# A change to a kernel

A Trainium2 kernel in Tile for eight cores. Each change is traced through the code before it is run; then its result is given, and at the end why.

## The inputs

From the reference program:

~~~python
D_MODEL = 2048
BATCH = 1
SEQ = 256
DEPTH = 1
CHUNK = 64
Q_BLOCK = 128
N_BRANCH = 3
D_RNN = D_MODEL // 2
N_RNN_BLOCKS = 8
RNN_BLOCK = D_RNN // N_RNN_BLOCKS
CONV_WIDTH = 4
LRU_C = 8.0
N_HEADS = 8
HEAD_DIM = 128
D_ATTN = N_HEADS * HEAD_DIM
D_POOL = D_MODEL // 2
POOL_WINDOWS = (2, 4, 8, 16)
N_POOL_GROUPS = 4
POOL_GROUP = D_POOL // N_POOL_GROUPS
D_FF = ((-(-8 * D_MODEL // 3) + 255) // 256) * 256
NORM_EPS = 1e-6
IN_SIZES = (D_RNN, D_RNN, D_ATTN, D_ATTN, D_ATTN, N_HEADS, D_POOL, N_BRANCH * D_MODEL)
D_IN = D_RNN * 2 + D_ATTN * 3 + N_HEADS + D_POOL + N_BRANCH * D_MODEL
kernel_name = "hybrid_rglru_fox_pool_block"
_drawn_inputs = setup_float32
def setup_float32(seed: int = 0) -> dict:
    key = jax.random.key(0)
    ks = jax.random.split(key, 24)
    f32 = jnp.float32
    nrm = lambda k, shape, s: jax.random.normal(k, shape, f32) * s
    a8 = jax.random.uniform(ks[10], (DEPTH, D_RNN), f32, 0.9, 0.999)
    a = a8 ** (1.0 / LRU_C)
    lru_lambda = jnp.log(a) - jnp.log1p(-a)
    return {
        "x": jax.random.normal(ks[0], (BATCH, SEQ, D_MODEL), f32),
        "g_mix": 1.0 + nrm(ks[1], (DEPTH, D_MODEL), 0.05),
        "w_in": nrm(ks[2], (DEPTH, D_MODEL, D_IN), D_MODEL ** -0.5),
        "b_forget": jax.random.uniform(ks[3], (DEPTH, N_HEADS), f32, 1.0, 4.0),
        "conv_w": nrm(ks[4], (DEPTH, CONV_WIDTH, D_RNN), CONV_WIDTH ** -0.5),
        "conv_b": nrm(ks[5], (DEPTH, D_RNN), 0.02),
        "w_rg": nrm(ks[6], (DEPTH, N_RNN_BLOCKS, RNN_BLOCK, RNN_BLOCK), RNN_BLOCK ** -0.5),
        "b_rg": nrm(ks[7], (DEPTH, D_RNN), 0.02),
        "w_ig": nrm(ks[8], (DEPTH, N_RNN_BLOCKS, RNN_BLOCK, RNN_BLOCK), RNN_BLOCK ** -0.5),
        "b_ig": nrm(ks[9], (DEPTH, D_RNN), 0.02),
        "lru_lambda": lru_lambda,
        "w_pool": nrm(ks[11], (DEPTH, N_POOL_GROUPS, POOL_GROUP, POOL_GROUP), POOL_GROUP ** -0.5),
        "pool_scale": 1.0 + nrm(ks[12], (DEPTH, D_POOL), 0.1),
        "w_branch_rnn": nrm(ks[13], (DEPTH, D_RNN, D_MODEL), D_RNN ** -0.5),
        "w_branch_attn": nrm(ks[14], (DEPTH, D_ATTN, D_MODEL), D_ATTN ** -0.5),
        "w_branch_pool": nrm(ks[15], (DEPTH, D_POOL, D_MODEL), D_POOL ** -0.5),
        "w_out": nrm(ks[16], (DEPTH, D_MODEL, D_MODEL), D_MODEL ** -0.5),
        "g_ffn": 1.0 + nrm(ks[17], (DEPTH, D_MODEL), 0.05),
        "w_ffn_in": nrm(ks[18], (DEPTH, D_MODEL, 2 * D_FF), D_MODEL ** -0.5),
        "w_ffn_out": nrm(ks[19], (DEPTH, D_FF, D_MODEL), D_FF ** -0.5),
        "g_final": 1.0 + nrm(ks[20], (D_MODEL,), 0.05),
    }
def setup_float32(seed=0):
    import zlib
    import numpy as np
    out = dict(_drawn_inputs(seed))
    spreads = {}
    factors = {'b_rg': 63.911, 'b_ig': 40.289}
    for name, (base, spread) in spreads.items():
        noise = np.random.default_rng([zlib.crc32(name.encode()), seed]).standard_normal(out[name].shape)
        drawn = base * np.exp(spread * noise) if base else spread * noise
        out[name] = __import__('jax').numpy.asarray(drawn.astype(out[name].dtype))
    for name, factor in factors.items():
        out[name] = (out[name] * factor).astype(out[name].dtype)
    return out
def setup_inputs():
    return {k: jnp.asarray(v).astype(jnp.bfloat16) for k, v in setup_float32(0).items()}
~~~

## The kernel

This version passes the check below. Parts that the changes do not touch are left out, as marked.

~~~python
import concourse.bass as bass
from concourse import mybir
BF = mybir.dt.bfloat16
F32 = mybir.dt.float32
ALU = mybir.AluOpType
AF = mybir.ActivationFunctionType
AX = mybir.AxisListType
ENG = mybir.EngineType
CORES = ("core_a", "core_b", "hbm")
D, S, FF = 2048, 256, 5632
FPC = FF // 8
# ... lines 12 to 19 stand in the diff
        "conv_w": (None, None, CORES),
        "conv_b": (None, CORES),
        "w_rg": (None, CORES, None, None),
        "b_rg": (None, CORES),
        "w_ig": (None, CORES, None, None),
        "b_ig": (None, CORES),
        "lru_lambda": (None, CORES),
        "w_pool": (None, ("core_a", "core_b"), None, "hbm"),
        "pool_scale": (None, CORES),
        "w_branch_rnn": (None, None, CORES),
        "w_branch_attn": (None, None, CORES),
        "w_branch_pool": (None, None, CORES),
        "w_out": (None, None, CORES),
        "g_ffn": (None, CORES),
        "w_ffn_out": (None, CORES, None),
    }
def kernel(tc, ins, outs):
    nc = tc.nc
    out = outs[0]
    pid_sp = nc.sync.partition_id()
    pid_dve = nc.vector.partition_id()
    from contextlib import ExitStack
    with ExitStack() as es:
        sb = es.enter_context(tc.sbuf_pool(name="sb", bufs=1))
        wk = es.enter_context(tc.sbuf_pool(name="wk", bufs=3))
        ps = es.enter_context(tc.psum_pool(name="ps", bufs=5))
        pq = es.enter_context(tc.psum_pool(name="pq", bufs=3))
        def PS(shape, name, dt=F32):
            return ps.tile(shape, dt, name=name, tag="mm")
        def PQ(shape, name, dt=F32):
# ... lines 50 to 73 stand in the diff
            big.append(i)
        x = ins["x"][0].rearrange("(h p) d -> p h d", p=128)
# ... lines 76 to 137 stand in the diff
        maskn = st([128, 128], BF, "maskn")
        nc.gpsimd.memset(maskn[:], 0.0)
        nc.gpsimd.affine_select(out=maskn[:], in_=maskn[:], pattern=[[-1, 128]], compare_op=ALU.is_ge,
                                fill=-1e30, base=0, channel_multiplier=1)
        tmt = st([128, 256], F32, "tmt")
        nc.gpsimd.iota(tmt[:], pattern=[[1, 256]], base=0, channel_multiplier=-1, allow_small_or_imprecise_dtypes=True)
        tp1 = st([128, 256], F32, "tp1")
        nc.gpsimd.iota(tp1[:], pattern=[[1, 256]], base=1, channel_multiplier=0, allow_small_or_imprecise_dtypes=True)
        sp1 = st([128, 1], F32, "sp1")
        nc.gpsimd.iota(sp1[:], pattern=[[1, 1]], base=1, channel_multiplier=1, allow_small_or_imprecise_dtypes=True)
        wtab = st([128, 8], F32, "wtab")
        for g, w in enumerate((2.0, 4.0, 8.0, 16.0)):
            nc.gpsimd.memset(wtab[:, 2 * g:2 * g + 2], w)
        wsel = st([128, 1], F32, "wsel")
        nc.vector.tensor_copy(wsel[:], wtab[:, bass.ds(pid_dve, 1)])
        nwsel = st([128, 1], F32, "nwsel")
        nc.vector.tensor_scalar(out=nwsel[:], in0=wsel[:], scalar1=-1.0, scalar2=None, op0=ALU.mult)
# ... lines 155 to 159 left out
        nc.vector.scalar_tensor_tensor(out=band[:], in0=tmt[:], scalar=wsel[:], in1=band[:], op0=ALU.is_lt, op1=ALU.mult)
# ... lines 161 to 169 left out
        vp = PQ([128, NROW], "vp", BF)
        nc.tensor.transpose(vp[:], vec[:], identb[0:NROW, 0:NROW])
        cst = st([128, NROW], F32, "cst")
        nc.vector.tensor_copy(cst[:], vp[:])
        def cc1(i):
            return cst[:, i:i + 1]
# ... lines 176 to 178 left out
        nc.scalar.activation(tn(0), cc1(R_LAM), AF.Abs)
        nc.scalar.activation(tn(1), tn(0), AF.Exp, scale=-1.0)
        nc.vector.tensor_scalar(out=tn(2), in0=tn(1), scalar1=1.0, scalar2=None, op0=ALU.add)
        nc.scalar.activation(tn(3), tn(2), AF.Ln)
        nc.vector.tensor_scalar(out=tn(4), in0=tn(2), scalar1=-1.0, scalar2=None, op0=ALU.add)
        nc.vector.tensor_scalar(out=tn(5), in0=tn(4), scalar1=0.0, scalar2=None, op0=ALU.is_equal)
        nc.vector.tensor_tensor(out=tn(4), in0=tn(4), in1=tn(5), op=ALU.add)
        nc.vector.reciprocal(tn(4), tn(4))
        nc.vector.scalar_tensor_tensor(out=tn(3), in0=tn(3), scalar=tn(4), in1=tn(5), op0=ALU.mult, op1=ALU.add)
        nc.vector.tensor_tensor(out=tn(3), in0=tn(3), in1=tn(1), op=ALU.mult)
        nc.vector.tensor_scalar(out=tn(6), in0=cc1(R_LAM), scalar1=0.0, scalar2=None, op0=ALU.min)
        nc.vector.tensor_tensor(out=tn(6), in0=tn(6), in1=tn(3), op=ALU.subtract)
        nc.vector.tensor_scalar(out=tn(7), in0=tn(6), scalar1=4.0, scalar2=None, op0=ALU.mult)
        nc.vector.tensor_scalar(out=tn(8), in0=tn(6), scalar1=-2.0, scalar2=None, op0=ALU.mult)
# ... lines 193 to 240 stand in the diff
        nc.scalar.copy(rx[:, 3:], p_rx[:])
        u = st([128, S], F32, "u")
        nc.vector.tensor_scalar(out=u[:], in0=rx[:, 0:S], scalar1=cc1(R_CW), scalar2=cc1(R_CB), op0=ALU.mult, op1=ALU.add)
        for k in range(1, 4):
            nc.vector.scalar_tensor_tensor(out=u[:], in0=rx[:, k:k + S], scalar=cc1(R_CW + k), in1=u[:],
                                           op0=ALU.mult, op1=ALU.add)
        ub = st([128, S], BF, "ub")
        nc.vector.tensor_copy(ub[:], u[:])
        p_ry = proj(w_ry, 0, "p_ry")
        p_ri = PQ([128, 2, S], "p_ri")
        nc.tensor.matmul(p_ri[:, 0, :], wrg[:], ub[:], start=True, stop=True)
        nc.tensor.matmul(p_ri[:, 1, :], wig[:], ub[:], start=True, stop=True)
        tr = st([128, S], F32, "tr", "tmt")
        ti = st([128, S], F32, "ti", "tp1")
        nc.scalar.activation(tr[:], p_ri[:, 0, :], AF.Tanh, bias=hbr, scale=0.5)
        nc.scalar.activation(ti[:], p_ri[:, 1, :], AF.Tanh, bias=hbi, scale=0.5)
        aa = st([128, S], F32, "aa", "band")
        nc.scalar.activation(aa[:], tr[:], AF.Exp, bias=ls4, scale=ls4)
        th = st([128, S], F32, "th")
        nc.scalar.activation(th[:], tr[:], AF.Tanh, bias=lsm2, scale=lsm2)
        iu = st([128, S], F32, "iu")
        nc.vector.scalar_tensor_tensor(out=iu[:], in0=ti[:], scalar=1.0, in1=u[:], op0=ALU.add, op1=ALU.mult)
        nc.vector.tensor_scalar(out=th[:], in0=th[:], scalar1=2.0 ** -60, scalar2=None, op0=ALU.max)
        ry = st([128, S], F32, "ry")
        nc.scalar.copy(ry[:], p_ry[:])
        g1 = st([128, S], F32, "g1")
        nc.gpsimd.tensor_tensor(out=g1[:], in0=ry[:], in1=ry[:], op=ALU.mult)
        nc.gpsimd.tensor_scalar(out=g1[:], in0=g1[:], scalar1=0.044715, scalar2=1.0, op0=ALU.mult, op1=ALU.add)
# ... lines 269 to 274 stand in the diff
        nc.scalar.activation(l0[:], th[:], AF.Ln)
        nc.vector.scalar_tensor_tensor(out=l0[:], in0=l0[:], scalar=0.5, in1=l1[:], op0=ALU.mult, op1=ALU.subtract)
        nc.scalar.activation(l0[:], l0[:], AF.Exp)
# ... lines 278 to 296 stand in the diff
        nc.vector.tensor_scalar(out=fl[:], in0=p_f[:], scalar1=bf32[:], scalar2=None, op0=ALU.add)
        fa = st([128, 2], F32, "fa")
        nc.scalar.activation(fa[:], fl[:], AF.Abs)
        nc.scalar.activation(fa[:], fa[:], AF.Exp, scale=-1.0)
        nc.scalar.activation(fa[:], fa[:], AF.Ln, bias=1.0)
        nc.vector.tensor_scalar(out=fl[:], in0=fl[:], scalar1=-1.0, scalar2=0.0, op0=ALU.mult, op1=ALU.max)
        nc.vector.tensor_tensor(out=fl[:], in0=fl[:], in1=fa[:], op=ALU.add)
        nls = st([128, 2, 128], F32, "nls")
        for h in range(2):
# ... lines 306 to 316 stand in the diff
        for h in range(2):
            nk = h + 1
            sc = PQ([128, nk, 128], f"sc{h}")
            for kb in range(nk):
                nc.tensor.matmul(sc[:, kb, :], qT[:, h * 128:(h + 1) * 128], kT[:, kb * 128:(kb + 1) * 128], start=True, stop=False)
                for j in range(kb):
                    nc.tensor.matmul(sc[:, kb, :], nls[:, j, :], ones[:], start=False, stop=False)
                nc.tensor.matmul(sc[:, kb, :], nls[:, kb, :], tri[:], start=False, stop=(kb != h))
                if kb == h:
                    nc.tensor.matmul(sc[:, kb, :], identb[:], maskn[:], start=False, stop=True)
            nc.vector.tensor_reduce(out=mx[:, h:h + 1], in_=sc[:], axis=AX.XY, op=ALU.max, negate=True)
            pr = prob[:, h:h + nk, :]
# ... lines 329 to 496 stand in the diff
~~~

## The check

Each version is built for the chip and then run in the instruction-level simulator with its race detector on. The run must end, and the outputs must be finite and agree with the reference within bounds. A version can fail by a data race, a semaphore race, a deadlock, NaN or inf, wrong values, a read of memory that it has not written, or a refusal by the build. The simulator fills memory that was never written with NaN and refuses most reads of bytes that still belong to an earlier tile. Tile gives a tile its slot at its first write; tiles of one tag take their slots in the order in which the code first writes them, while other ready work may be reordered; a deadlock over slots is found when the kernel is built.

## Change 1, to the kernel above

~~~diff
--- before.py
+++ after.py
@@ -12,8 +12,8 @@
 KB = D // 128
 EPS = 1e-6
 OFF_RX, OFF_RY, OFF_Q, OFF_K, OFF_V, OFF_F, OFF_P, OFF_G = 0, 1024, 2048, 3072, 4096, 5120, 5128, 6152
-R_GMIX, R_CW, R_CB, R_BR, R_BI, R_LAM, R_PS, R_GF = 0, 16, 20, 21, 22, 23, 24, 25
-NROW = 27
+R_CW, R_CB, R_BR, R_BI, R_LAM, R_PS, R_GF = 0, 4, 5, 6, 7, 8, 9
+NROW = 11
 def input_shard_spec():
     return {
         "b_forget": (None, CORES),
@@ -50,24 +50,30 @@
             return pq.tile(shape, dt, name=name, tag="sm")
         def st(shape, dt, name, tag=None):
             return sb.tile(shape, dt, name=name, tag=tag or name)
+        es.enter_context(tc.manual_schedule(engines={ENG.PE}))
+        G4 = [(0, 64), (64, 64), (128, 64), (192, 64)]
+        GI = [(0, 64), (64, 64), (128, 128)]
+        GO = [(0, 128), (128, 64), (192, 64)]
         ysrc = [st([128, S], BF, f"ysrc{b}") for b in range(3)]
         yall = [st([128, 8, S], BF, f"yall{b}") for b in range(3)]
-        msrc = [st([128, 2, 128], BF, f"msrc{h}") for h in range(2)]
-        mall = [st([128, 8, 2, 128], BF, f"mall{h}") for h in range(2)]
-        XW = 129
-        xsrc = [st([128, XW], F32, f"xsrc{h}") for h in range(2)]
-        xall = [st([128, 8, XW], F32, f"xall{h}") for h in range(2)]
-        rsrc = st([128, 8, 2, 2, 16], BF, "rsrc")
-        rall = st([128, 8, 2, 2, 16], BF, "rall")
-        pall = [st([128, 8, 16, 16], BF, f"pall{h}") for h in range(2)]
-        fsrc = [st([128, 256], BF, f"fsrc{h}") for h in range(2)]
-        fall = [st([128, 8, 256], BF, f"fall{h}") for h in range(2)]
-        shared = yall + mall + xall + [rall] + pall + fall
-        xt = st([128, 2, D], BF, "xt", "xt")
+        msrc = [st([128, 2, n], BF, f"msrc{i}") for i, (t0, n) in enumerate(G4)]
+        mall = [st([128, 8, 2, n], BF, f"mall{i}") for i, (t0, n) in enumerate(G4)]
+        xsrc = [st([128, n + 1], F32, f"xsrc{i}") for i, (t0, n) in enumerate(G4)]
+        xall = [st([128, 8, n + 1], F32, f"xall{i}") for i, (t0, n) in enumerate(G4)]
+        rsrc = [st([128, 8, 2, n // 8], BF, f"rsrc{i}") for i, (t0, n) in enumerate(GO)]
+        rall = [st([128, 8, 2, n // 8], BF, f"rall{i}") for i, (t0, n) in enumerate(GO)]
+        pall = [st([128, 8, 16, n // 8], BF, f"pall{i}") for i, (t0, n) in enumerate(GO)]
+        fsrc = [st([n, 256], BF, f"fsrc{i}") for i, (t0, n) in enumerate(GO)]
+        fall = [st([n, 8, 256], BF, f"fall{i}") for i, (t0, n) in enumerate(GO)]
+        shared = yall + mall + xall + rall + pall + fall
+        xh = st([128, 2, 2, D], BF, "xh", "a1")
+        xt, hn = xh[:, 0], xh[:, 1]
         big = []
-        def load(t, src):
+        def load(t, src, pace=True):
             i = nc.sync.dma_start(out=t, in_=src)
-            if len(big) >= 7:
+            if not pace:
+                return
+            if len(big) >= 8:
                 tc.add_manual_dep(i.ins, big[-3].ins.name,
                                   mybir.DependencyInfo(mybir.DependencyClass.Sync, mybir.DependencyReason.DATA),
                                   reason="pace")
@@ -76,62 +82,101 @@
         for h in range(2):
             load(xt[:, h, :], x[:, h, :])
         w_in = ins["w_in"][0].rearrange("(k p) c -> p k c", p=128)
-        vec = st([NROW, 128], BF, "vec")
-        small = nc.gpsimd
-        small.dma_start(out=vec[R_GMIX:R_GMIX + 16, :], in_=ins["g_mix"][0].rearrange("(k p) -> k p", p=128))
-        small.dma_start(out=vec[R_CW:R_CW + 4, :], in_=ins["conv_w"][0])
-        for r, n in ((R_CB, "conv_b"), (R_BR, "b_rg"), (R_BI, "b_ig"), (R_LAM, "lru_lambda"), (R_PS, "pool_scale")):
-            small.dma_start(out=vec[r:r + 1, :], in_=ins[n][:])
-        small.dma_start(out=vec[R_GF:R_GF + 2, :], in_=ins["g_ffn"][0].rearrange("(k p) -> k p", p=128))
-        bfg = st([128, 1], BF, "bfg")
-        small.dma_start(out=bfg[:], in_=ins["b_forget"][0].partition_broadcast(128))
-        gfin = st([128, 256], BF, "gfin")
-        gf2 = ins["g_final"][:].rearrange("(k f) -> k f", k=8)
-        for k in range(8):
-            small.dma_start(out=gfin[k * 16:(k + 1) * 16, :], in_=gf2[k].partition_broadcast(16))
-        def w_cols(name, off, width, stride):
-            t = st([128, KB, width], BF, name)
+        gmv = st([16, 128], BF, "gmv")
+        nc.scalar.dma_start(out=gmv[:], in_=ins["g_mix"][0].rearrange("(k p) -> k p", p=128))
+        def w_cols(name, off, width, stride, t=None):
+            if t is None:
+                t = st([128, KB, width], BF, name)
             load(t[:], w_in[:, :, bass.ds(pid_sp * stride + off, width)])
             return t
         w_rx = w_cols("w_rx", OFF_RX, 128, 128)
+        vec = st([NROW, 128], BF, "vec")
+        load(vec[R_CW:R_CW + 4, :], ins["conv_w"][0], False)
+        for r, n in ((R_CB, "conv_b"), (R_BR, "b_rg"), (R_BI, "b_ig"), (R_LAM, "lru_lambda"), (R_PS, "pool_scale")):
+            load(vec[r:r + 1, :], ins[n][:], False)
+        load(vec[R_GF:R_GF + 2, :], ins["g_ffn"][0].rearrange("(k p) -> k p", p=128), False)
         wrg = st([128, 128], BF, "wrg")
         wig = st([128, 128], BF, "wig")
-        load(wrg[:], ins["w_rg"][0, 0])
-        load(wig[:], ins["w_ig"][0, 0])
+        load(wrg[:], ins["w_rg"][0, 0], False)
+        load(wig[:], ins["w_ig"][0, 0], False)
         w_ry = w_cols("w_ry", OFF_RY, 128, 128)
+        w_g = st([128, 3, KB, 256], BF, "w_g", "a2")
+        w_cols("", OFF_G, 256, 256, w_g[:, 0])
         w_k = w_cols("w_k", OFF_K, 128, 128)
         w_q = w_cols("w_q", OFF_Q, 128, 128)
         w_f = st([128, KB, 1], BF, "w_f")
-        load(w_f[:], w_in[:, :, bass.ds(pid_sp + OFF_F, 1)])
+        load(w_f[:], w_in[:, :, bass.ds(pid_sp + OFF_F, 1)], False)
+        bfg = st([128, 1], BF, "bfg")
+        load(bfg[:], ins["b_forget"][0].partition_broadcast(128), False)
         w_v = w_cols("w_v", OFF_V, 128, 128)
+        w_cols("", OFF_G + D, 256, 256, w_g[:, 1])
         w_p = st([128, KB, 256], BF, "w_p")
         load(w_p[:], w_in[:, :, bass.ds((pid_sp // 2) * 256 + OFF_P, 256)])
         w_pl = st([128, 2, 128], BF, "w_pl")
-        load(w_pl[:], ins["w_pool"][0, 0].rearrange("(k p) c -> p k c", p=128))
-        w_g = [w_cols(f"w_g{b}", OFF_G + b * D, 256, 256) for b in range(3)]
+        load(w_pl[:], ins["w_pool"][0, 0].rearrange("(k p) c -> p k c", p=128), False)
+        w_cols("", OFF_G + 2 * D, 256, 256, w_g[:, 2])
         wb = []
-        for n in ("w_branch_rnn", "w_branch_pool", "w_branch_attn"):
+        for n in ("w_branch_rnn", "w_branch_attn", "w_branch_pool"):
             t = st([128, 8, 256], BF, n)
             load(t[:], ins[n][0].rearrange("(k p) c -> p k c", p=128))
             wb.append(t)
         wo = st([128, KB, 256], BF, "wo")
-        load(wo[:], ins["w_out"][0].rearrange("(k p) c -> p k c", p=128))
+        wov = ins["w_out"][0].rearrange("(k p) c -> p k c", p=128)
+        for k in range(0, KB, 8):
+            load(wo[:, k:k + 8, :], wov[:, k:k + 8, :])
         xo = st([128, 2, 256], BF, "xo")
-        load(xo[:], x[:, :, bass.ds(pid_sp * 256, 256)])
-        w_fi = ins["w_ffn_in"][0].rearrange("(k p) c -> p k c", p=128)
+        load(xo[:], x[:, :, bass.ds(pid_sp * 256, 256)], False)
+        gfin = {}
+        def load_gfin(n):
+            t8 = n // 8
+            t = st([8 * t8, 256], BF, f"gfin{n}")
+            gf2 = ins["g_final"][:].rearrange("(k f) -> k f", k=8)
+            for k in range(8):
+                nc.gpsimd.dma_start(out=t[k * t8:(k + 1) * t8, :], in_=gf2[k].partition_broadcast(t8))
+            gfin[n] = t
+        onesq = st([128, 128], BF, "onesq")
+        nc.gpsimd.memset(onesq[:], 1.0)
+        onesb = onesq[:, 0:1]
+        identb = st([128, 128], BF, "identb")
+        nc.gpsimd.affine_select(out=identb[:], in_=onesq[:], pattern=[[-1, 128]], compare_op=ALU.is_equal,
+                                fill=0.0, base=0, channel_multiplier=1)
+        neghalf = st([128, 2], F32, "neghalf")
+        nc.gpsimd.memset(neghalf[:], -0.5)
         ones = st([128, 128], F32, "ones")
         nc.gpsimd.memset(ones[:], 1.0)
-        onesb = st([128, 1], BF, "onesb")
-        nc.gpsimd.memset(onesb[:], 1.0)
         ident = st([128, 128], F32, "ident")
         nc.gpsimd.affine_select(out=ident[:], in_=ones[:], pattern=[[-1, 128]], compare_op=ALU.is_equal,
                                 fill=0.0, base=0, channel_multiplier=1)
-        identb = st([128, 128], BF, "identb")
-        nc.vector.tensor_copy(identb[:], ident[:])
-        onesq = st([128, 128], BF, "onesq")
-        nc.gpsimd.memset(onesq[:], 1.0)
-        m16 = st([128, 16], F32, "m16")
-        nc.vector.tensor_reduce(out=m16[:], in_=ident[:].rearrange("p (k t) -> p t k", t=16), axis=AX.X, op=ALU.add)
+        vp = PQ([128, 16], "vp", BF)
+        nc.tensor.transpose(vp[:], gmv[:], identb[0:16, 0:16])
+        gmx = st([128, 16], F32, "gmx")
+        nc.vector.tensor_copy(gmx[:], vp[:])
+        ss = st([128, 4], F32, "ss")
+        junk = st([128, D], BF, "junk")
+        HD = D // 2
+        for h in range(2):
+            nc.scalar.activation(junk[:, 0:HD], xt[:, h, 0:HD], AF.Square, accum_out=ss[:, h:h + 1])
+            nc.vector.scalar_tensor_tensor(out=junk[:, HD:D], in0=xt[:, h, HD:D], scalar=1.0, in1=xt[:, h, HD:D],
+                                           op0=ALU.mult, op1=ALU.mult, accum_out=ss[:, 2 + h:3 + h])
+            nc.vector.tensor_tensor(out=ss[:, h:h + 1], in0=ss[:, h:h + 1], in1=ss[:, 2 + h:3 + h], op=ALU.add)
+            nc.vector.tensor_scalar(out=ss[:, h:h + 1], in0=ss[:, h:h + 1], scalar1=1.0 / D, scalar2=EPS,
+                                    op0=ALU.mult, op1=ALU.add)
+            nc.gpsimd.tensor_tensor(out=ss[:, h:h + 1], in0=ss[:, h:h + 1], in1=neghalf[:, 0:1], op=ALU.pow)
+            nc.vector.tensor_scalar(out=hn[:, h, :], in0=xt[:, h, :], scalar1=ss[:, h:h + 1], scalar2=None, op0=ALU.mult)
+        hT = st([128, KB, S], BF, "hT")
+        for q4 in range(4):
+            pt = PS([128, 4, S], "pt", BF)
+            for h in range(2):
+                for kk in range(4):
+                    k = q4 * 4 + kk
+                    nc.tensor.transpose(pt[:, kk, h * 128:(h + 1) * 128], hn[:, h, k * 128:(k + 1) * 128], identb[:])
+            if q4 % 2 == 0:
+                nc.vector.tensor_tensor(out=hT[:, q4 * 4:q4 * 4 + 4, :], in0=pt[:],
+                                        in1=gmx[:, q4 * 4:q4 * 4 + 4].unsqueeze(2).to_broadcast([128, 4, S]), op=ALU.mult)
+            else:
+                for kk in range(4):
+                    k = q4 * 4 + kk
+                    nc.scalar.activation(hT[:, k, :], pt[:, kk, :], AF.Copy, scale=gmx[:, k:k + 1])
         tri = st([128, 128], F32, "tri")
         nc.gpsimd.affine_select(out=tri[:], in_=ones[:], pattern=[[1, 128]], compare_op=ALU.is_ge,
                                 fill=0.0, base=0, channel_multiplier=-1)
@@ -193,48 +238,29 @@
         nc.vector.tensor_scalar(out=tn(9), in0=cc1(R_BR), scalar1=0.5, scalar2=None, op0=ALU.mult)
         nc.vector.tensor_scalar(out=tn(10), in0=cc1(R_BI), scalar1=0.5, scalar2=None, op0=ALU.mult)
         ls4, lsm2, hbr, hbi = tn(7), tn(8), tn(9), tn(10)
-        hn = st([128, 2, D], BF, "hn")
-        ss = st([128, 2], F32, "ss")
-        junk = st([128, D], BF, "junk")
-        epsd = st([128, 1], F32, "epsd")
-        nc.gpsimd.memset(epsd[:], EPS)
-        neghalf = st([128, 1], F32, "neghalf")
-        nc.gpsimd.memset(neghalf[:], -0.5)
-        for h in range(2):
-            nc.scalar.activation(junk[:], xt[:, h, :], AF.Square, accum_out=ss[:, h:h + 1])
-            nc.vector.tensor_scalar(out=ss[:, h:h + 1], in0=ss[:, h:h + 1], scalar1=1.0 / D, scalar2=EPS,
-                                    op0=ALU.mult, op1=ALU.add)
-            nc.gpsimd.tensor_tensor(out=ss[:, h:h + 1], in0=ss[:, h:h + 1], in1=neghalf[:], op=ALU.pow)
-            nc.vector.tensor_scalar(out=hn[:, h, :], in0=xt[:, h, :], scalar1=ss[:, h:h + 1], scalar2=None, op0=ALU.mult)
-        hT = st([128, KB, S], BF, "hT")
-        for q4 in range(4):
-            pt = PS([128, 4, S], "pt", BF)
-            for kk in range(4):
-                for h in range(2):
-                    k = q4 * 4 + kk
-                    nc.tensor.transpose(pt[:, kk, h * 128:(h + 1) * 128], hn[:, h, k * 128:(k + 1) * 128], identb[:])
-            if q4 % 2 == 0:
-                nc.vector.tensor_tensor(out=hT[:, q4 * 4:q4 * 4 + 4, :], in0=pt[:],
-                                        in1=cst[:, q4 * 4:q4 * 4 + 4].unsqueeze(2).to_broadcast([128, 4, S]), op=ALU.mult)
-            else:
-                for kk in range(4):
-                    k = q4 * 4 + kk
-                    nc.scalar.activation(hT[:, k, :], pt[:, kk, :], AF.Copy, scale=cc1(k))
         def proj(w, a, name):
             p = PS([128, S], name)
             for k in range(KB):
                 nc.tensor.matmul(p[:], w[:, k, a:a + 128], hT[:, k, :], start=(k == 0), stop=(k == KB - 1))
             return p
-        cc = es.enter_context(tc.collective(replica_groups=[list(range(8))], shared_outs=[t[:] for t in shared], sems=14))
-        semi = iter(range(14))
+        NSEM = 3 + 4 + 4 + 1 + 3 + 3 + 2
+        cc = es.enter_context(tc.collective(replica_groups=[list(range(8))], shared_outs=[t[:] for t in shared], sems=NSEM))
+        semi = iter(range(NSEM))
         def gather(dst, src, pat="R p f -> S p R f"):
             s = cc.sems[next(semi)]
-            n = cc.remote_dma_broadcast_einops(dst, src, remote_sem=s, repeat=pat)
+            cc.remote_dma_broadcast_einops(dst, src, remote_sem=s, repeat=pat)
             cc.wait_inc(s, 16, acquire=[dst])
-        def a2a(dst, src, pat):
+        def a2a(dst, src, pat="R p S f -> S p R f"):
             s = cc.sems[next(semi)]
             cc.remote_dma_broadcast_einops(dst, src, remote_sem=s, rearrange=pat)
             cc.wait_inc(s, 16, acquire=[dst])
+        gt = st([128, 2, 3, S], BF, "gt")
+        def gate(b, j):
+            p_g = proj(w_g[:, b], j * 128, "p_g")
+            nc.scalar.activation(gt[:, j, b, :], p_g[:], AF.Tanh, scale=0.5)
+        def tokmajor(w, width, p, h, ks):
+            for k in ks:
+                nc.tensor.matmul(p, hT[:, k, h * 128:(h + 1) * 128], w[:, k, 0:width], start=(k == 0), stop=(k == KB - 1))
         p_rx = proj(w_rx, 0, "p_rx")
         rx = st([128, 3 + S], F32, "rx")
         nc.vector.memset(rx[:, 0:3], 0.0)
@@ -269,6 +295,8 @@
         nc.gpsimd.tensor_tensor(out=g1[:], in0=g1[:], in1=ry[:], op=ALU.mult)
         nc.scalar.activation(g1[:], g1[:], AF.Tanh, scale=0.7978845608028654)
         nc.vector.scalar_tensor_tensor(out=g1[:], in0=g1[:], scalar=1.0, in1=ry[:], op0=ALU.add, op1=ALU.mult)
+        gate(0, 0)
+        gate(0, 1)
         l1 = st([128, S], F32, "l1")
         nc.scalar.activation(l1[:], th[:], AF.Ln, bias=1.0)
         l0 = st([128, S], F32, "l0")
@@ -278,19 +306,17 @@
         nc.vector.tensor_tensor(out=iu[:], in0=iu[:], in1=l0[:], op=ALU.mult)
         hh = st([128, S], F32, "hh")
         nc.vector.tensor_tensor_scan(hh[:], aa[:], iu[:], 0.0, ALU.mult, ALU.add)
-        nc.vector.scalar_tensor_tensor(out=ysrc[0][:], in0=g1[:], scalar=0.5, in1=hh[:], op0=ALU.mult, op1=ALU.mult)
+        nc.vector.scalar_tensor_tensor(out=ysrc[0][:], in0=g1[:], scalar=0.25, in1=hh[:], op0=ALU.mult, op1=ALU.mult)
         gather(yall[0][:], ysrc[0][:])
         p_k = proj(w_k, 0, "p_k")
         kT = st([128, S], BF, "kT")
-        nc.scalar.copy(kT[:], p_k[:])
+        nc.vector.tensor_copy(kT[:], p_k[:])
         p_q = proj(w_q, 0, "p_q")
         qT = st([128, S], BF, "qT")
-        nc.scalar.mul(qT[:], p_q[:], 128.0 ** -0.5)
+        nc.vector.tensor_scalar(out=qT[:], in0=p_q[:], scalar1=128.0 ** -0.5, scalar2=None, op0=ALU.mult)
         p_f = PQ([128, 2], "p_f")
         for h in range(2):
-            for k in range(KB):
-                nc.tensor.matmul(p_f[:, h:h + 1], hT[:, k, h * 128:(h + 1) * 128], w_f[:, k, :],
-                                 start=(k == 0), stop=(k == KB - 1))
+            tokmajor(w_f, 1, p_f[:, h:h + 1], h, range(KB))
         bf32 = st([128, 1], F32, "bf32")
         nc.vector.tensor_copy(bf32[:], bfg[:])
         fl = st([128, 2], F32, "fl")
@@ -306,11 +332,10 @@
             nc.vector.tensor_scalar(out=nls[:, h, :], in0=ones[:], scalar1=fl[:, h:h + 1], scalar2=None, op0=ALU.mult)
         p_v = PS([128, 2, 128], "p_v")
         for h in range(2):
-            for k in range(KB):
-                nc.tensor.matmul(p_v[:, h, :], hT[:, k, h * 128:(h + 1) * 128], w_v[:, k, :],
-                                 start=(k == 0), stop=(k == KB - 1))
+            tokmajor(w_v, 128, p_v[:, h, :], h, range(KB))
         vt = st([128, 2, 128], BF, "vt")
-        nc.scalar.copy(vt[:], p_v[:])
+        nc.vector.tensor_copy(vt[:], p_v[:])
+        gate(1, 0)
         prob = st([128, 3, 128], BF, "prob")
         mx = st([128, 2], F32, "mx")
         rs = st([128, 2], F32, "rs")
@@ -329,168 +354,219 @@
             nc.scalar.activation(pr, sc[:], AF.Exp, bias=mx[:, h:h + 1], accum_out=rs[:, h:h + 1])
             nc.vector.reciprocal(rs[:, h:h + 1], rs[:, h:h + 1])
             nc.vector.tensor_scalar(out=pr, in0=pr, scalar1=rs[:, h:h + 1], scalar2=None, op0=ALU.mult)
-        ptp = PQ([128, 3, 128], "ptp", BF)
-        for i in range(3):
-            nc.tensor.transpose(ptp[:, i, :], prob[:, i, :], identb[:])
-        pT = st([128, 3, 128], BF, "pT")
-        nc.vector.tensor_copy(pT[:], ptp[:])
+        gate(1, 1)
+        p_ps = []
+        for h in range(2):
+            p_p = PS([128, 256], "p_p")
+            tokmajor(w_p, 256, p_p[:], h, range(KB))
+            p_ps.append(p_p)
+            if h == 0:
+                ptp = PQ([128, 3, 128], "ptp", BF)
+                for i in range(3):
+                    nc.tensor.transpose(ptp[:, i, :], prob[:, i, :], identb[:])
+                pT = st([128, 3, 128], BF, "pT")
+                nc.vector.tensor_copy(pT[:], ptp[:])
         p_o = PQ([128, S], "p_o")
         nc.tensor.matmul(p_o[:, 0:128], vt[:, 0, :], pT[:, 0, :], start=True, stop=True)
         nc.tensor.matmul(p_o[:, 128:256], vt[:, 0, :], pT[:, 1, :], start=True, stop=False)
         nc.tensor.matmul(p_o[:, 128:256], vt[:, 1, :], pT[:, 2, :], start=False, stop=True)
-        nc.vector.tensor_copy(ysrc[2][:], p_o[:])
-        gather(yall[2][:], ysrc[2][:])
+        nc.vector.tensor_scalar(out=ysrc[1][:], in0=p_o[:], scalar1=0.5, scalar2=None, op0=ALU.mult)
+        gather(yall[1][:], ysrc[1][:])
         ut = st([128, 2, 256], BF, "ut")
         for h in range(2):
-            p_p = PS([128, 256], "p_p")
-            for k in range(KB):
-                nc.tensor.matmul(p_p[:], hT[:, k, h * 128:(h + 1) * 128], w_p[:, k, :], start=(k == 0), stop=(k == KB - 1))
-            nc.scalar.copy(ut[:, h, :], p_p[:])
+            nc.scalar.copy(ut[:, h, :], p_ps[h][:])
+        gate(2, 0)
         pooled = st([128, 2, S], BF, "pooled")
         for c in range(2):
             pw = PQ([128, S], "pw")
             nc.tensor.matmul(pw[:], ut[:, 0, c * 128:(c + 1) * 128], B0[:], start=True, stop=False)
             nc.tensor.matmul(pw[:, 128:256], ut[:, 1, c * 128:(c + 1) * 128], B1[:], start=False, stop=True)
             nc.vector.tensor_tensor(out=pooled[:, c, :], in0=pw[:], in1=icnt[:], op=ALU.mult)
+        p_g = PS([128, S], "p_g")
+        for k in range(8):
+            nc.tensor.matmul(p_g[:], w_g[:, 2, k, 128:256], hT[:, k, :], start=(k == 0), stop=False)
         p_yc = PQ([128, S], "p_yc")
         for c in range(2):
             nc.tensor.matmul(p_yc[:], w_pl[:, c, :], pooled[:, c, :], start=(c == 0), stop=(c == 1))
-        nc.vector.tensor_scalar(out=ysrc[1][:], in0=p_yc[:], scalar1=cc1(R_PS), scalar2=None, op0=ALU.mult)
-        gather(yall[1][:], ysrc[1][:])
-        gt = st([128, 2, 3, S], BF, "gt")
-        for bi, b in enumerate((0, 2, 1)):
-            for j in range(2):
-                p_g = proj(w_g[b], j * 128, "p_g")
-                nc.scalar.activation(gt[:, j, bi, :], p_g[:], AF.Tanh, scale=0.5)
-        wfi = []
-        for i, (a, b) in enumerate(((0, 256), (256, 512), (512, 704))):
-            tags = (("w_g0", "w_p"), ("w_g1", "w_g2"), ("xt", "hn"))[i]
-            pair = []
-            for gu in range(2):
-                t = st([128, KB, b - a], BF, f"wfi{i}{gu}", tags[gu])
-                load(t[:], w_fi[:, :, bass.ds(pid_sp * FPC + gu * FF + a, b - a)])
-                pair.append(t)
-            wfi.append(pair)
-        for h in range(2):
-            t0, t1 = h * 128, (h + 1) * 128
-            for j in range(2):
-                pb = PS([128, 3, 128], "pb")
-                for bi in range(3):
+        nc.vector.tensor_scalar(out=ysrc[2][:], in0=p_yc[:], scalar1=cc1(R_PS), scalar2=0.5, op0=ALU.mult, op1=ALU.mult)
+        gather(yall[2][:], ysrc[2][:])
+        for k in range(8, KB):
+            nc.tensor.matmul(p_g[:], w_g[:, 2, k, 128:256], hT[:, k, :], start=False, stop=(k == KB - 1))
+        nc.scalar.activation(gt[:, 1, 2, :], p_g[:], AF.Tanh, scale=0.5)
+        w_fi = ins["w_ffn_in"][0].rearrange("(k p) (g c) -> p k g c", p=128, g=2)
+        wA = st([128, KB, 2, 256], BF, "wA", "a1")
+        wB = st([128, KB, 2, 448], BF, "wB", "a2")
+        for wt_, a, n in ((wA, 0, 256), (wB, 256, 448)):
+            for k in range(0, KB, 4):
+                for gu in range(2):
+                    load(wt_[:, k:k + 4, gu, :], w_fi[:, k:k + 4, gu, bass.ds(pid_sp * FPC + a, n)])
+        for i, (t0, n) in enumerate(G4):
+            pb = PS([128, 2, 3, n], "pb")
+            for b in range(3):
+                for j in range(2):
                     for k in range(8):
-                        nc.tensor.matmul(pb[:, bi, :], wb[bi][:, k, j * 128:(j + 1) * 128], yall[bi][:, k, t0:t1],
+                        nc.tensor.matmul(pb[:, j, b, :], wb[b][:, k, j * 128:(j + 1) * 128], yall[b][:, k, t0:t0 + n],
                                          start=(k == 0), stop=(k == 7))
-                m3 = wk.tile([128, 3, 128], F32, name="m3")
-                nc.vector.scalar_tensor_tensor(out=m3[:], in0=gt[:, j, :, t0:t1], scalar=1.0, in1=pb[:], op0=ALU.add, op1=ALU.mult)
-                nc.vector.tensor_tensor(out=m3[:, 0, :], in0=m3[:, 0, :], in1=m3[:, 1, :], op=ALU.add)
-                nc.vector.tensor_tensor(out=m3[:, 0, :], in0=m3[:, 0, :], in1=m3[:, 2, :], op=ALU.add)
-                nc.scalar.mul(msrc[h][:, j, :], m3[:, 0, :], 0.5)
-            gather(mall[h][:], msrc[h][:], "R p j f -> S p R j f")
+            m3 = wk.tile([128, 2, 3, n], F32, name="m3")
+            nc.vector.scalar_tensor_tensor(out=m3[:].rearrange("p j b t -> p (j b) t"),
+                                           in0=gt[:, :, :, t0:t0 + n].rearrange("p j b t -> p (j b) t"), scalar=1.0,
+                                           in1=pb[:].rearrange("p j b t -> p (j b) t"), op0=ALU.add, op1=ALU.mult)
+            nc.vector.tensor_tensor(out=m3[:, :, 0, :], in0=m3[:, :, 0, :], in1=m3[:, :, 1, :], op=ALU.add)
+            nc.vector.tensor_tensor(out=msrc[i][:], in0=m3[:, :, 0, :], in1=m3[:, :, 2, :], op=ALU.add)
+            gather(mall[i][:], msrc[i][:], "R p j f -> S p R j f")
         wfo = []
         for k, tg in enumerate(("w_rx", "w_ry", "w_k", "w_q", "w_v", "w_branch_attn")):
             t = st([128, D], BF, f"wfo{k}", tg)
             if k < 5:
                 load(t[:], ins["w_ffn_out"][0, k * 128:(k + 1) * 128, :])
             else:
+                nc.gpsimd.memset(t[0:64, :], 0.0)
                 load(t[64:128, :], ins["w_ffn_out"][0, 640:704, :])
             wfo.append(t)
-        for h in range(2):
-            t0, t1 = h * 128, (h + 1) * 128
-            px = PS([128, 2, 128], "px")
+        for i, (t0, n) in enumerate(G4):
+            px = PS([128, 2, n], "px")
+            h, o = t0 // 128, t0 % 128
             for j in range(2):
+                nc.tensor.matmul(px[:, j, :], xo[:, h, j * 128:(j + 1) * 128], identb[:, o:o + n], start=True, stop=False)
                 for k in range(KB):
-                    nc.tensor.matmul(px[:, j, :], wo[:, k, j * 128:(j + 1) * 128], mall[h][:, k // 2, k % 2, :],
-                                     start=(k == 0), stop=False)
-                nc.tensor.matmul(px[:, j, :], xo[:, h, j * 128:(j + 1) * 128], identb[:], start=False, stop=True)
-            sq = wk.tile([128, 2, 128], BF, name="sq")
+                    nc.tensor.matmul(px[:, j, :], wo[:, k, j * 128:(j + 1) * 128], mall[i][:, k // 2, k % 2, :],
+                                     start=False, stop=(k == KB - 1))
+            sq = wk.tile([128, 2, n], BF, name="sq")
             nc.scalar.activation(sq[:], px[:], AF.Square)
             for j in range(2):
-                nc.vector.tensor_scalar(out=xsrc[h][:, j * 64:(j + 1) * 64].bitcast(BF), in0=px[:, j, :], scalar1=cc1(R_GF + j),
-                                        scalar2=None, op0=ALU.mult)
+                nc.vector.tensor_scalar(out=xsrc[i][:, j * n // 2:(j + 1) * n // 2].bitcast(BF), in0=px[:, j, :],
+                                        scalar1=cc1(R_GF + j), scalar2=None, op0=ALU.mult)
             p_s = PQ([128, 1], "p_s")
             for j in range(2):
-                nc.tensor.matmul(p_s[:], sq[:, j, :], onesb[:], start=(j == 0), stop=(j == 1))
-            nc.vector.tensor_copy(xsrc[h][:, 128:129], p_s[:])
-            gather(xall[h][:], xsrc[h][:])
-            for j in range(2):
-                nc.vector.tensor_copy(rsrc[:, :, h, j, :], px[:, j, :].rearrange("p (s t) -> p s t", s=8))
-        a2a(rall[:].rearrange("p r h j t -> p r (h j t)"), rsrc[:].rearrange("p s h j t -> p s (h j t)"), "R p S f -> S p R f")
-        wt = st([128, KB, 128], BF, "wt", "w_branch_pool")
-        nc.gpsimd.tensor_copy(wt[:, :, 0:64], wfi[2][0][:, :, 128:192])
-        nc.gpsimd.tensor_copy(wt[:, :, 64:128], wfi[2][1][:, :, 128:192])
-        act = [st([128, 6, 128], BF, f"act{h}") for h in range(2)]
-        for h in range(2):
-            r2 = wk.tile([128, 1], F32, name="r2")
-            nc.vector.tensor_reduce(out=r2[:], in_=xall[h][:, :, 128:129], axis=AX.XY, op=ALU.add)
-            nc.vector.tensor_scalar(out=r2[:], in0=r2[:], scalar1=1.0 / D, scalar2=EPS, op0=ALU.mult, op1=ALU.add)
-            nc.gpsimd.tensor_tensor(out=r2[:], in0=r2[:], in1=neghalf[:], op=ALU.pow)
-            dg = wk.tile([128, 128], F32, name="dg")
-            nc.vector.tensor_scalar(out=dg[:], in0=ident[:], scalar1=r2[:], scalar2=None, op0=ALU.mult)
-            p_r = PQ([128, 128], "p_r")
-            nc.tensor.matmul(p_r[:], ones[:], dg[:], start=True, stop=True)
-            rbc = wk.tile([128, 128], F32, name="rbc")
-            nc.vector.tensor_copy(rbc[:], p_r[:])
-            def xk(k):
-                return xall[h][:, k // 2, (k % 2) * 64:(k % 2 + 1) * 64].bitcast(BF)
-            for j in range(5):
-                pf = PS([128, 2, 128], "pf")
+                nc.tensor.matmul(p_s[0:n, :], sq[:, j, :], onesb, start=(j == 0), stop=(j == 1))
+            nc.vector.tensor_copy(xsrc[i][0:n, n:n + 1], p_s[0:n, :])
+            gather(xall[i][:], xsrc[i][:])
+            for gi, (s0, m) in enumerate(GO):
+                if s0 <= t0 < s0 + m:
+                    c0 = (t0 - s0) // (m // 8)
+                    c1 = c0 + n // (m // 8)
+                    nc.vector.tensor_copy(rsrc[gi][:, c0:c1, :, :].rearrange("p s j t -> p j s t"),
+                                          px[:].rearrange("p j (s t) -> p j s t", t=m // 8))
+                    if s0 + m == t0 + n:
+                        a2a(rall[gi][:].rearrange("p r j t -> p r (j t)"), rsrc[gi][:].rearrange("p s j t -> p s (j t)"))
+        wt = st([128, KB, 2, 64], BF, "wt", "w_branch_pool")
+        nc.gpsimd.tensor_copy(wt[:], wB[:, :, :, 384:448])
+        act = st([128, 6, S], BF, "act")
+        nc.gpsimd.memset(act[0:64, 5, :], 0.0)
+        xdg = {}
+        for gi, (t0, n) in enumerate(GI):
+            parts = [(i, s0 - t0, m) for i, (s0, m) in enumerate(G4) if t0 <= s0 < t0 + n]
+            rbc = wk.tile([128, n], F32, name=f"rbc{n}")
+            p_r = PQ([128, n], "p_r")
+            for i, o, m in parts:
+                r2 = wk.tile([128, 1], F32, name="r2")
+                nc.vector.tensor_reduce(out=r2[0:m, :], in_=xall[i][0:m, :, m:m + 1], axis=AX.XY, op=ALU.add)
+                nc.vector.tensor_scalar(out=r2[0:m, :], in0=r2[0:m, :], scalar1=1.0 / D, scalar2=EPS, op0=ALU.mult, op1=ALU.add)
+                nc.gpsimd.tensor_tensor(out=r2[0:m, :], in0=r2[0:m, :], in1=neghalf[0:m, 0:1], op=ALU.pow)
+                dg = wk.tile([128, m], F32, name="dg")
+                nc.vector.tensor_scalar(out=dg[0:m, :], in0=ident[0:m, 0:m], scalar1=r2[0:m, :], scalar2=None, op0=ALU.mult)
+                xdg[(gi, i)] = dg
+            def xk(i, m, k):
+                return xall[i][:, k // 2, (k % 2) * (m // 2):(k % 2 + 1) * (m // 2)].bitcast(BF)
+            def rbcast():
+                for i, o, m in parts:
+                    nc.tensor.matmul(p_r[:, o:o + m], ones[0:m, :], xdg[(gi, i)][0:m, :], start=True, stop=True)
+                nc.vector.tensor_copy(rbc[:], p_r[:])
+            def finish(pf, j):
+                zt = wk.tile([128, 2, n], F32, name=f"zt{n}")
+                nc.vector.tensor_tensor(out=zt[:], in0=pf, in1=rbc[:].unsqueeze(1).to_broadcast([128, 2, n]), op=ALU.mult)
+                sg = wk.tile([128, n], F32, name=f"sg{n}")
+                nc.scalar.activation(sg[:], zt[:, 0, :], AF.Silu)
+                nc.vector.tensor_tensor(out=act[:, j, t0:t0 + n], in0=sg[:], in1=zt[:, 1, :], op=ALU.mult)
+            if gi == 0:
+                pfs = [PS([128, 2, n], "pf0"), PS([128, 2, n], "pf1")]
+                for kq in range(0, KB, 4):
+                    for j in range(2):
+                        for gu in range(2):
+                            for k in range(kq, kq + 4):
+                                nc.tensor.matmul(pfs[j][:, gu, :], wA[:, k, gu, j * 128:(j + 1) * 128], xk(0, n, k),
+                                                 start=(k == 0), stop=(k == KB - 1))
+                rbcast()
+                for j in range(2):
+                    finish(pfs[j][:], j)
+            for j in range(2 if gi == 0 else 0, 5):
+                pf = PS([128, 2, n], "pf")
+                w, jj = (wA, j) if j < 2 else (wB, j - 2)
                 for gu in range(2):
-                    w = wfi[j // 2][gu]
-                    for k in range(KB):
-                        nc.tensor.matmul(pf[:, gu, :], w[:, k, (j % 2) * 128:(j % 2 + 1) * 128], xk(k), start=(k == 0), stop=(k == KB - 1))
-                zt = wk.tile([128, 2, 128], F32, name="zt")
-                nc.vector.tensor_tensor(out=zt[:], in0=pf[:], in1=rbc[:].unsqueeze(1).to_broadcast([128, 2, 128]), op=ALU.mult)
-                sg = wk.tile([128, 128], F32, name="sg")
-                nc.scalar.activation(sg[:], zt[:, 0, :], AF.Silu)
-                nc.vector.tensor_tensor(out=act[h][:, j, :], in0=sg[:], in1=zt[:, 1, :], op=ALU.mult)
-            pf = PS([128, 128], "pf")
-            for k in range(KB):
-                nc.tensor.matmul(pf[:], wt[:, k, :], xk(k), start=(k == 0), stop=(k == KB - 1))
-            zt = wk.tile([128, 128], F32, name="ztt")
+                    for i, o, m in parts:
+                        for k in range(KB):
+                            nc.tensor.matmul(pf[:, gu, o:o + m], w[:, k, gu, jj * 128:(jj + 1) * 128], xk(i, m, k),
+                                             start=(k == 0), stop=(k == KB - 1))
+                if j == 0:
+                    rbcast()
+                finish(pf[:], j)
+            pf = PS([128, n], "pf")
+            for i, o, m in parts:
+                for k in range(KB):
+                    nc.tensor.matmul(pf[:, o:o + m], wt[:, k].rearrange("p g c -> p (g c)"), xk(i, m, k),
+                                     start=(k == 0), stop=(k == KB - 1))
+            zt = wk.tile([128, n], F32, name=f"ztt{n}")
             nc.vector.tensor_tensor(out=zt[:], in0=pf[:], in1=rbc[:], op=ALU.mult)
-            sg = wk.tile([128, 128], F32, name="sgt")
+            sg = wk.tile([128, n], F32, name=f"sgt{n}")
             nc.scalar.activation(sg[64:128, :], zt[0:64, :], AF.Silu)
-            nc.vector.tensor_tensor(out=act[h][64:128, 5, :], in0=sg[64:128, :], in1=zt[64:128, :], op=ALU.mult)
-        psrc = [st([128, 8, 16, 16], BF, f"psrc{h}", ("junk", "w_branch_rnn")[h]) for h in range(2)]
-        for h in range(2):
-            for c4 in range(4):
-                po = PS([128, 4, 128], "po")
-                for ci in range(4):
-                    c = c4 * 4 + ci
-                    for k in range(5):
-                        nc.tensor.matmul(po[:, ci, :], wfo[k][:, c * 128:(c + 1) * 128], act[h][:, k, :], start=(k == 0), stop=False)
-                    nc.tensor.matmul(po[:, ci, :], wfo[5][64:128, c * 128:(c + 1) * 128], act[h][64:128, 5, :], start=False, stop=True)
-                dst = psrc[h][:, :, c4 * 4:c4 * 4 + 4, :].rearrange("p s c t -> p c s t")
-                src = po[:].rearrange("p c (s t) -> p c s t", s=8)
-                if c4 % 2 == 0:
-                    nc.vector.tensor_copy(dst, src)
-                else:
-                    nc.scalar.copy(dst, src)
-            a2a(pall[h][:].rearrange("p r k t -> p r (k t)"), psrc[h][:].rearrange("p s k t -> p s (k t)"), "R p S f -> S p R f")
-        for h in range(2):
-            py = PQ([128, 16, 16], "py")
+            nc.vector.tensor_tensor(out=act[64:128, 5, t0:t0 + n], in0=sg[64:128, :], in1=zt[64:128, :], op=ALU.mult)
+        load_gfin(128)
+        load_gfin(64)
+        m16 = {}
+        for n in (128, 64):
+            m16[n] = st([n, n // 8], F32, f"m16_{n}")
+            nc.vector.tensor_reduce(out=m16[n][:], in_=ident[0:n, 0:n].rearrange("p (k t) -> p t k", t=n // 8), axis=AX.X, op=ALU.add)
+        psrc = [st([128, 8, 16, n // 8], BF, f"psrc{i}", ("junk", "w_branch_rnn", "wo")[i]) for i, (t0, n) in enumerate(GO)]
+        def ffn_out(gi):
+            t0, n = GO[gi]
+            nb = 512 // n
+            for c4 in range(0, 16, nb):
+                po = PS([128, nb, n], "po")
+                for ci in range(nb):
+                    c = c4 + ci
+                    for k in range(6):
+                        nc.tensor.matmul(po[:, ci, :], wfo[k][:, c * 128:(c + 1) * 128], act[:, k, t0:t0 + n], start=(k == 0), stop=(k == 5))
+                for e, (c0, c1) in enumerate(((0, nb // 2), (nb // 2, nb))):
+                    dst = psrc[gi][:, :, c4 + c0:c4 + c1, :].rearrange("p s c t -> p c s t")
+                    src = po[:, c0:c1, :].rearrange("p c (s t) -> p c s t", s=8)
+                    if e == 0:
+                        nc.vector.tensor_copy(dst, src)
+                    else:
+                        nc.scalar.copy(dst, src)
+            a2a(pall[gi][:].rearrange("p r k t -> p r (k t)"), psrc[gi][:].rearrange("p s k t -> p s (k t)"))
+        def final(gi):
+            t0, n = GO[gi]
+            t8 = n // 8
+            py = PQ([128, 16, t8], "py")
+            nc.tensor.matmul(py[:], identb[:], rall[gi][:], start=True, stop=False)
             for r in range(8):
-                nc.tensor.matmul(py[:], identb[:], pall[h][:, r], start=(r == 0), stop=False)
-            nc.tensor.matmul(py[:], identb[:], rall[:, :, h], start=False, stop=True)
-            yt = wk.tile([128, 2, 8, 16], BF, name="yt")
+                nc.tensor.matmul(py[:], identb[:], pall[gi][:, r], start=False, stop=(r == 7))
+            yt = wk.tile([128, 2, 8, t8], BF, name=f"yt{n}")
             pyv = py[:].rearrange("p (k a) t -> p a k t", a=2)
             nc.vector.tensor_copy(yt[:], pyv)
-            y2 = wk.tile([128, 2, 8, 16], BF, name="y2")
+            y2 = wk.tile([128, 2, 8, t8], BF, name=f"y2{n}")
             nc.scalar.activation(y2[:], pyv, AF.Square)
-            p_n = PQ([128, 16], "p_n")
+            pz = PQ([n, 2, 128], "pz", BF)
+            for a in range(2):
+                nc.tensor.transpose(pz[:, a, :], yt[:, a].rearrange("p k t -> p (k t)"), identb[:])
+            p_n = PQ([128, t8], "p_n")
             for k in range(16):
                 nc.tensor.matmul(p_n[:], onesq[:], y2[:, k // 8, k % 8, :], start=(k == 0), stop=(k == 15))
             rn = wk.tile([128, 1], F32, name="rn")
             rj = wk.tile([128, 16], F32, name="rj")
-            nc.vector.scalar_tensor_tensor(out=rj[:], in0=p_n[:], scalar=1.0 / D, in1=m16[:], op0=ALU.mult, op1=ALU.mult,
-                                           accum_out=rn[:])
-            nc.vector.tensor_scalar(out=rn[:], in0=rn[:], scalar1=EPS, scalar2=None, op0=ALU.add)
-            nc.gpsimd.tensor_tensor(out=rn[:], in0=rn[:], in1=neghalf[:], op=ALU.pow)
-            pz = PQ([128, 2, 128], "pz", BF)
-            for a in range(2):
-                nc.tensor.transpose(pz[:, a, :], yt[:, a].rearrange("p k t -> p (k t)"), identb[:])
-            nc.vector.scalar_tensor_tensor(out=fsrc[h][:], in0=pz[:].rearrange("p a f -> p (a f)"), scalar=rn[:], in1=gfin[:],
-                                           op0=ALU.mult, op1=ALU.mult)
-            gather(fall[h][:], fsrc[h][:])
-            ov = out[0, h * 128:(h + 1) * 128, :].rearrange("(r t) (k f) -> k t r f", r=8, k=8)
+            nc.vector.scalar_tensor_tensor(out=rj[0:n, 0:t8], in0=p_n[0:n, :], scalar=1.0 / D, in1=m16[n][:], op0=ALU.mult,
+                                           op1=ALU.mult, accum_out=rn[0:n, :])
+            nc.vector.tensor_scalar(out=rn[0:n, :], in0=rn[0:n, :], scalar1=EPS, scalar2=None, op0=ALU.add)
+            nc.gpsimd.tensor_tensor(out=rn[0:n, :], in0=rn[0:n, :], in1=neghalf[0:n, 0:1], op=ALU.pow)
+            nc.vector.scalar_tensor_tensor(out=fsrc[gi][:], in0=pz[:].rearrange("p a f -> p (a f)"), scalar=rn[0:n, :],
+                                           in1=gfin[n][:], op0=ALU.mult, op1=ALU.mult)
+            gather(fall[gi][:], fsrc[gi][:])
+            ov = out[0, t0:t0 + n, :].rearrange("(r t) (k f) -> k t r f", r=8, k=8)
             for k in range(8):
-                nc.sync.dma_start(out=ov[k], in_=fall[h][k * 16:(k + 1) * 16])
+                (nc.sync if k % 2 == 0 else nc.scalar).dma_start(out=ov[k], in_=fall[gi][k * t8:(k + 1) * t8])
+        ffn_out(0)
+        ffn_out(1)
+        final(0)
+        ffn_out(2)
+        final(1)
+        final(2)
~~~

### Trace

1. The diff, hunk by hunk.
   - Constants: `R_*` is renumbered and `NROW` becomes 11.
   - Tiles: token groups G4, GI and GO are added. Exchange tiles are split per group. `xh` takes tag a1, PE gets a manual schedule, and pacing changes to 8.
   - Loads: `gmv`, `vec`, one `w_g` under tag a2, reordered `wb`, `load_gfin`, and an earlier norm with split sum of squares.
   - The old norm block goes. The semaphore count becomes NSEM = 20. `gate` and `tokmajor` are added.
   - Recurrence, attention and pool: scales 0.25 and 0.5 on `ysrc`, branch order 0, 1, 2, evacuations moved to VectorE, and gates interleaved.
   - Mixing and FFN: four groups of 64 tokens, `wA` and `wB` in a1 and a2, new `pfs` accumulation, `wfo[5]` zero rows, and `ffn_out` and `final` per group.

2. Are all rows of `vec` written under the new numbers? conv_w fills 0–3, the loop fills 4–8, and g_ffn fills 9–10, which makes 11. g_mix moves to `gmv` and then `gmx`, which replaces both `cst[:, q4*4...]` and `cc1(k)`. The transpose uses `identb[0:16, 0:16]`, written earlier by `affine_select` from `onesq`. Every new name has its writer.

3. Norm. ScalarE writes `junk[:, 0:HD]` with `accum_out=ss[:, h:h+1]`, and VectorE writes the other half with `ss[:, 2+h:3+h]`. Both accumulators are F32 and are added before the 1/D scale, so the whole row is counted. `hn` and `xt` are disjoint halves of `xh`.

4. Tag sizes per partition. `xh` is 2·2·2048·2 = 16384 bytes and `wA` is 16·2·256·2 = 16384. `w_g` is 24576 and `wB` is 16·2·448·2 = 28672, so a2 takes the larger. `wt` is 4096 in a 4096 slot; `psrc` is 4096, 2048 and 2048. The removed separate FFN tiles and `w_g0..2` offset the new zero-padding and split tiles. The full total cannot be formed from the printed lines.

5. Branch pairing and scale. Gate b uses offset `OFF_G + b*D`. The old code paired w_g[2] with the pool branch and w_g[1] with attention. Now b = 1 is attention (`w_branch_attn`, `ysrc[1]`) and b = 2 is pool. The 0.5 formerly on `msrc` is folded in: 0.25 for the recurrence, 0.5 for attention, and `scalar2=0.5` for pool. The arithmetic matches.

6. Semaphores. The gathers number 3 for `yall`, 4 for `mall`, 4 for `xall` and 3 for `fall`, which is 14. The all-to-alls number 3 for `rall` and 3 for `pall`, giving 20. NSEM is 3+4+4+1+3+3+2 = 20, so each exchange has its own semaphore.

7. PE order against slots. mm has 5 slots and sm has 3. Around attention the live mm tiles are `p_ps[0]`, `p_ps[1]` and `p_g`. The opened `p_g` waits through `p_yc`, which uses sm. In the FFN, `pfs` holds two mm tiles while `rbcast` writes an sm tile. In `final`, `py`, `pz` and `p_n` fill three sm slots, and all are read without further PE work. `wB` waits only for gate matmuls that come earlier. No cycle appears in these lines.

8. Bank sizes. `pb` is 2·3·64·4 = 1536 bytes, `po` is 512·4 = 2048, and `pf` at n = 128 is 1024. Each fits one bank.

9. `xsrc[i]` is [128, 65], and its last column is written only by `xsrc[i][0:n, n:n+1]` with n = 64. `gather(xall[i][:], xsrc[i][:])` sends all 128 partitions, so column 64 of partitions 64–127 travels unwritten. Does a computation use it? The reduction takes `xall[i][0:m, :, m:m+1]` with m = 64, and `xk` covers columns 0–63 only. The NaN fill is therefore never computed on. `xsrc` has its own tag, so no earlier tile owns those bytes. Whether a bare copy of NaN fill is reported cannot be read from the printed lines; this stays a secondary risk of E or G.

10. Half-row operands elsewhere. `act[0:64, 5, :]` and `wfo[5]` rows 0–63 are set to 0 on GpSimd, so the sixth full-depth matmul adds zero there. `dg[0:m]`, `r2[0:m]` and `rn[0:n]` are read only over the rows written.

11. Group order in PSUM for `pb`, `px` and `po`: each (j, b) or ci group runs from its start to its stop before the next begins in that bank. A later start clears bits but not finished data, as the Trainium skill's PSUM page says. These are sound.

12. `pfs` has a different order. The loops are `for kq in range(0, KB, 4)`, then j, then gu, then four k, with `start=(k == 0)`. Each `pfs[j]` is [128, 2, 64] F32, 512 bytes, so gu = 0 (columns 0–63) and gu = 1 (columns 64–127) share one bank and all four quadrants. Are two accumulation groups open there at once? By hand for `pfs[0]`:
   - kq = 0, gu = 0: k = 0 starts and sets the bits of columns 0–63; k = 1–3 add.
   - kq = 0, gu = 1: k = 0 starts. The Trainium skill's PSUM page says this clears the written-bits of the whole 2 KiB bank on the quadrants written, so columns 0–63 lose theirs while holding the sum of k = 0–3.
   - kq = 4, gu = 0: k = 4 has start False. Its columns' bits are clear, so it overwrites; k = 5–7 then add.
   - kq = 4, gu = 1: its bits are still set, so it adds.
   - kq = 8 and kq = 12: no further start, so both add.

   The gu = 0 half ends with k = 4–15 and lacks k = 0–3. `pfs[1]` does the same. PE's manual order fixes this sequence.

13. Does anything restore the lost part? `finish(pfs[j][:], j)` multiplies by `rbc`, applies Silu to `zt[:, 0, :]` (the gu = 0 half), and writes `act[:, j, 0:64]`. No memset or start-free pattern guards the bank. Thus 256 of each core's 704 FFN channels, for tokens 0–63, use a gate missing a quarter of its contraction. The values are finite, and the FFN term is comparable with the residual, so the change in the output is not rounding.

14. Later `pf` loops for GI entries 1 and 2 finish each gu and part group before the next, so only the first group is hit. The two `p_r` parts are single start-and-stop matmuls on disjoint columns.

15. Weighing. The `pfs` interleaving is certain on every schedule and on a chip gives finite but wrong gates. The unwritten `xsrc` column comes earlier in time but reaches no computation, so it counts only if a copy of fill is itself reported. Wrong values are the expected first failure.

Verdict before the run: it gives wrong values (chance of passing: 13 in 100).

### Result

The version was refused by the build.

~~~text
ValueError: Not enough space for pool "wk" with 24.375 kb per partition, max_allocated=0 in MemoryType.SB. There was 15.84375 kb per partition left
Pool allocated at kernel.py:50
~~~

## Why change 1 failed

Another version passed the same check. Against the failing version (the hunks that bear on the fault; 2 others are left out):

~~~diff
--- before.py
+++ after.py
@@ -41,7 +41,7 @@
     from contextlib import ExitStack
     with ExitStack() as es:
         sb = es.enter_context(tc.sbuf_pool(name="sb", bufs=1))
-        wk = es.enter_context(tc.sbuf_pool(name="wk", bufs=3))
+        wk = es.enter_context(tc.sbuf_pool(name="wk", bufs=2))
         ps = es.enter_context(tc.psum_pool(name="ps", bufs=5))
         pq = es.enter_context(tc.psum_pool(name="pq", bufs=3))
         def PS(shape, name, dt=F32):
@@ -451,7 +453,7 @@
                         a2a(rall[gi][:].rearrange("p r j t -> p r (j t)"), rsrc[gi][:].rearrange("p s j t -> p s (j t)"))
         wt = st([128, KB, 2, 64], BF, "wt", "w_branch_pool")
         nc.gpsimd.tensor_copy(wt[:], wB[:, :, :, 384:448])
-        act = st([128, 6, S], BF, "act")
+        act = st([128, 6, S], BF, "act", "w_p")
         nc.gpsimd.memset(act[0:64, 5, :], 0.0)
         xdg = {}
         for gi, (t0, n) in enumerate(GI):
~~~

The message reports SBUF space: pool "wk" wants 24.375 kb per partition and 15.84375 are left. Counting each tile name as a tag, padded to 32 bytes, `wk` holds:
- `m3` 1536 and `sq` 256
- `rbc` 256 + 512, `dg` 256, `zt` 512 + 1024
- `sg`, `ztt` and `sgt`, 256 + 512 each
- `yt` and `y2`, 512 + 256 each
- `r2` 32, `rn` 32, `rj` 64

That is 8320 bytes; times `bufs=3` it is 24960, exactly the message's figure. The old `wk` came to 6784 × 3 = 20352. The growth comes from names such as `name=f"zt{n}"`, which make separate tags for 64 and 128.

`sb` also grew, by about 9568 bytes: `wB` under a2 +4096, a third `fall` +4096, a third `fsrc` +512, a second `gfin` +512, `gmv` +256, the rest small. The need exceeds what is left by 8736 bytes.

Two lines of the repair remove this. `bufs=2` lowers `wk` to 16640 bytes, still 416 above the 16224 left. `"act", "w_p"` puts the 3072-byte `act` into the 8192-byte `w_p` slot, leaving 19296. Both are needed, and they cure the shortage, since less space is really required. The rule that decides is the builder's capacity check, from the message; the Trainium skill gives about 208 KiB usable per partition.

On a chip. The build refuses this version, so no program exists and nothing reaches a chip.

The trace in hindsight. Step 4 went wrong. It assumed that "The removed separate FFN tiles and `w_g0..2` offset the new zero-padding and split tiles" and stopped there because the full total cannot be formed from the printed lines. That last part is true, but a lower bound can be formed, and it was enough. The old FFN tiles were aliased by `tags = (("w_g0", "w_p"), ("w_g1", "w_g2"), ("xt", "hn"))[i]`, so removing them freed nothing, and a2 grew from 24576 to 28672 bytes. The step did not list `fall`, `fsrc` or `gfin`, and no step visited the tags of `wk`.

The printed `sb` tiles alone sum to about 190 KiB. Adding 24.375 gives about 214.5, above the Trainium skill's 208, before any left-out tile is counted.

Step 12's second fault, the two open groups in `pfs`, is likely real by the skill's zero-region rule, but not run. By a hunk left out above, the passing version lacks it: each group gets its own `PS([128, n], "pfk")`. Step 9's unwritten `xsrc` column is also not run; the passing version, also outside the printed hunks, writes it with `nc.gpsimd.memset(xsrc[i][:, n:n + 1], 0.0)`. Step 15 ranked these without a space sum, so its "Wrong values are the expected first failure" was false: the build refused the version before any value was computed.

To carry over. When a change splits tiles by group and names them by size, add up every tag times `bufs` in each pool, count aliased slots at their largest tile, and compare the printed sum with the roughly 208 KiB the Trainium skill gives.
